# A change to a kernel

A Trainium2 kernel in raw Bass. Each change is traced through the code before it is run; then its result is given, and at the end why.

## The inputs

From the reference program:

~~~python
D_MODEL = 1024
BATCH = 1
SEQ = 256
DEPTH = 2
CTX_LEN = 256
GRID_W = 64
N_HEADS = 16
HEAD_DIM = D_MODEL // N_HEADS
D_FF = 2816
N_MIXERS = 2
NA_KH_MAX = 8
NA_KW = 16
NA_QC = 16
NA_KBW = 2 * NA_KW
CONV_W = 3
ROPE_BASE = 10000.0
N_MOD = 9
N_NA_LAYERS = (DEPTH + N_MIXERS - 1) // N_MIXERS
N_CONV_LAYERS = DEPTH // N_MIXERS
DN_ALPHA = (2.0 * DEPTH) ** 0.25
DN_BETA = (8.0 * DEPTH) ** -0.25
LN_EPS = 1e-6
N_META = 16
CHUNK = 128
PAD = CHUNK
ROPE_THETA = 10000.0
EPS = 1e-6
LB_FLOOR = 1e-30
RET_HEADS = 4
RET_DK = 128
RET_DV = 256
HG_HEADS = 8
HG_DK = 128
HG_DV = 128
DA_HEADS = 8
DA_DH = 64
DA_DV = 2 * DA_DH
N_BRANCH = 3
BRANCH_WIDTH = 1024
Q_BLOCK = 128
MASK_VALUE = -1e30
RET_QK_W = RET_HEADS * RET_DK
RET_V_W = RET_HEADS * RET_DV
HG_K_W = HG_HEADS * HG_DK
HG_V_W = HG_HEADS * HG_DV
DA_QK_W = DA_HEADS * 2 * DA_DH
DA_V_W = DA_HEADS * DA_DV
IN_WIDTH = sum(IN_SPLITS)
F32 = jnp.float32
_drawn_inputs = setup_inputs
def setup_inputs(seed=0):
    out = dict(first_inputs(seed))
    for name, value in second_inputs(seed + 1).items():
        if name != "x":
            out[name + "_2"] = value
    return out
def setup_inputs(seed=0):
    import zlib
    import numpy as np
    out = dict(_drawn_inputs(seed))
    spreads = {}
    factors = {'na_rpb': 26.951,
     'hg_lb_2': 13.119,
     'da_subln_g_2': 4.827,
     'norm_ffn_g_2': 2.842,
     'ffn_conv_b_2': 5.51,
     'norm_final_g_2': 8.114}
    for name, (base, spread) in spreads.items():
        noise = np.random.default_rng([zlib.crc32(name.encode()), seed]).standard_normal(out[name].shape)
        drawn = base * np.exp(spread * noise) if base else spread * noise
        out[name] = jnp.asarray(drawn.astype(out[name].dtype))
    for name, factor in factors.items():
        out[name] = (out[name] * factor).astype(out[name].dtype)
    return out
~~~

## The kernel

This version passes the check below. Parts that the changes do not touch are left out, as marked.

~~~python
from contextlib import ExitStack
import math
import numpy as np
import concourse.bass as bass
from concourse import mybir
F32 = mybir.dt.float32
F32R = mybir.dt.float32r
I32 = mybir.dt.int32
ALU = mybir.AluOpType
ACT = mybir.ActivationFunctionType
AX = mybir.AxisListType
P = 128
D = 1024
KT = D // P
F = 2816
FT = F // P
SEQ = 256
CTX = 256
N_META = 16
T1 = SEQ + CTX
T2 = N_META + SEQ
DEPTH = 2
PW = 512
UW = 256
NSLOT = 4
SHALLOW = ((0, 4), (4, 4))
DEEP = ((0, 4), (4, 4), (8, 4), (12, 4), (16, 3), (19, 3))
ADA = DEPTH * 9 * D // PW
# ... lines 29 to 36 stand in the diff
RH = 4
HH = 8
DH = 8
ALPHA = (2.0 * DEPTH) ** 0.25
EPS = 1e-6
IN_W = 13312
TURN = 4
CHUNKS = ((0, 128), (128, 128), (256, 16))
LEVELS = (1, 2, 4, 8, 16, 32, 64)
NEG = -1e30
COLS = {}
_at = 0
for _name, _n in (("c", 2 * KT), ("ada_b", DEPTH * 9 * KT), ("ln_g", DEPTH * 3 * KT), ("ln_b", DEPTH * 3 * KT),
                  ("mix_g", DEPTH * KT), ("ffn_g", DEPTH * KT), ("final_g", KT), ("sc_w", 3 * KT),
                  ("conv_w", DEPTH * 3 * 2 * FT), ("conv_b", DEPTH * 2 * FT), ("hg_lb", DEPTH * KT),
                  ("subln", DEPTH), ("lam", DEPTH * 4)):
    COLS[_name] = _at
    _at += _n
NCOL = _at
C1 = {"ident": 0, "rot": 128, "cos": 256, "sin": 512, "colmask": 768, "fold": 832}
NC1 = 840
C2 = {"rot_r": 0, "rot_d": 128, "cos_r": 256, "sin_r": 528, "cos_d": 800, "sin_d": 1072,
# ... lines 59 to 67 left out
def first_constants():
# ... lines 69 to 79 left out
    for p in range(P):
# ... lines 81 to 84 left out
        if p % 32 < 2 * TURN:
# ... lines 86 to 118 left out
def gemm_steps(w):
    steps = []
    def add(name, units, src, layer=0, t0=0, T=SEQ, kch=SHALLOW, unroll=False):
        steps.append(dict(name=name, units=units, src=src, layer=layer, t0=t0, T=T, kch=kch, unroll=unroll))
    def plain(ap, col0=0):
        v = ap.rearrange("(k p) n -> p k n", p=P)
        def src(u, k0, nk):
            n0 = (nk + 1) // 2
            return [(v[:, k0 + a:k0 + b, bass.ds(col0 + UW * u, UW)], slice(a, b), slice(0, UW))
                    for a, b in ((0, n0), (n0, nk))]
        return src
    def paired(ap, first, second):
        v = ap.rearrange("(k p) n -> p k n", p=P)
        def src(u, k0, nk):
            return [(v[:, k0:k0 + nk, bass.ds(at + P * u, P)], slice(0, nk), slice(x * P, (x + 1) * P))
                    for x, at in enumerate((first, second))]
        return src
    for layer in range(DEPTH):
        for r in range(3):
            T = T1 if (layer, r) == (0, 0) else SEQ
            if r != 1:
                half = 0 if r == 0 else 1
                add("glu", FT, paired(w["ffn_w_in"][layer, half], 0, F), layer, T=T, unroll=(layer, r) == (0, 0))
                add("res", 4, plain(w["ffn_w_out"][layer, half]), layer, T=T, kch=DEEP)
                steps[-1]["r"] = r
            elif layer == 0:
# ... lines 145 to 149 left out
                add("res", 4, plain(w["na_w_out"][0]), layer)
                steps[-1]["r"] = r
            else:
                add("cgate", 8, paired(w["sc_w_in"][0], D, 2 * D), layer)
                add("bgate", 4, plain(w["sc_w_in"][0], 0), layer)
                add("res", 4, plain(w["sc_w_out"][0]), layer)
                steps[-1]["r"] = r
            steps[-1]["norm"] = True
    for layer in range(DEPTH):
# ... lines 159 to 185 left out
    U, S = 0, 0
    for s in steps:
        s["U0"], s["S0"] = U, S
# ... lines 189 to 191 left out
def part_hosts():
    return [S0 + x // group * group * n // parts for S0, n, parts, group in ADA_HOSTS for x in range(parts)]
HOST = part_hosts()
def ada_parts(S):
    return [A for A in range(ADA_PARTS) if HOST[A] == S] if isinstance(S, int) else ()
def turn_of(A):
    return 1 + A // (4 * TURN)
def turn_host(t):
    return HOST[4 * TURN * t - 1] + (2 if t in ON_DVE else 0)
RPB_W = 128
def two_block_kernel(nc, w, tokens, meta, cols_d, const1_d, const2_d, rpb_d, rpb_skew, out_d):
    steps, n_chunks = gemm_steps(w)
    ctx = ExitStack()
    with ctx:
# ... lines 206 to 219 left out
        raw = R.take("raw", [P, NSLOT, 4, UW])
        high = R.take("high", [P, NSLOT, 4, UW], F32R)
        low = R.take("low", [P, NSLOT, 4, UW], F32R)
# ... lines 223 to 235 left out
        A = Region(common_end)
# ... lines 237 to 243 left out
        GU = Region(inner).take("GU", [P, 4, T1])
        A2 = Region(inner)
        TC = A2.take("TC", [P, KT, T1])
        TQ = A2.take("TQ", [P, KT, T1])
        E1 = Region(A.at)
        e1_at = (A.at + 31) // 32 * 32
        SG = E1.take("SG", [P, 2, T1])
        SC0 = 2 * (TURN - 1)
        SCW = E1.take("SCW", [P, KT, SC0 + 32])
        adarow = E1.take("adarow", [P, T1])[:]
        acc2 = E1.take("acc2", [P, PW])[:]
        ONEW = E1.take("ONEW", [P, 2 * TURN + 31])
        silu = E1.take("silu", [P, 2 * KT])
        e1_end = E1.at
        A3 = Region(inner)
        raw0 = A3.take("raw0", [P, 4 * ADA_FIRST, 4, UW])
        scf = A3.take("scf", [P, 4 * 2 * KT])
        parts_at = [Region(at).take(f"part{q}", [P, 4, UW]) for q, at in enumerate(
            [inner + 4 * T1 * f for f in (FT + 20, FT + 18, FT + 16, 20, 18, 16)]
            + [common_end + 4 * T1 * f for f in (0, 2, 4, 6, KT + 1, KT + 3, KT + 5)]
            + [inner + 4 * T1 * (2 * FT - 2), inner, inner + 4 * T1 * 2])]
        acc3 = Region(common_end + 4 * T1 * (2 * KT - 1)).take("acc3", [P, PW])[:]
        ROWS, TAIL, TOP = range(6, 13), 13, (14, 15)
# ... lines 267 to 273 stand in the diff
            part_slot.append(min(part_room(HOST[A]), key=lambda q: used.get(q, -1)))
        def ada_acc(t, x):
            if x == 3:
                return acc3 if t in (5, 6) else adarow
            return acc2 if x == 2 else (RS if t < 5 else SG)[:, x, :]
        A4 = Region(inner)
        NQ = A4.take("NQ", [P, KT, SEQ])
        NK = A4.take("NK", [P, KT, T1])
        NV = A4.take("NV", [P, 4, D])
        NVT = A4.take("NVT", [P, KT, T1])
        TBZ = A4.take("TBZ", [P, NH * 6 * GRID_W + CTX])
        TB = TBZ[:, 0:NH * 6 * GRID_W].rearrange("p (h j c) -> p h j c", j=6, c=GRID_W)
        NT = Region(A4.at - 4 * (NH * 6 * GRID_W + CTX) - 4 * KT * T1)
        SB = NT.take("SB", [P, 4, T1])
        PT = NT.take("PT", [P, 4, T1])
        SB2 = Region(e1_at).take("SB2", [P, 2, T1])
        nst = A4.take("nst", [P, 6, 4])
        A5 = Region(inner + 2 * 4 * FT * T1 // 2)
        UP = A5.take("UP", [P, KT, SEQ + 2])
        CV = A5.take("CV", [P, KT, SEQ])
        A5.at = max(A5.at, e1_end)
        con2 = Region(arena // 32 * 32 - 4 * NC2 - 32).take("con2", [P, NC2])
        B = Region(common_end)
# ... lines 297 to 333 left out
        s_raw = [sem(f"raw_slot{q}_loaded") for q in range(NSLOT)]
# ... lines 335 to 338 left out
        s_chunk = sem("chunks_multiplied")
# ... lines 340 to 354 left out
        s_mod = sem("ada_columns_ready")
# ... lines 356 to 376 left out
        for s in steps:
            s["act0"], s["mid0"], s["hid0"], s["gb0"], s["part0"] = act, mid, hid, gb, parts
            s["wide"] = s["name"] in ("glu", "res") and s["T"] == SEQ
            act += (2 if s["name"] == "glu" and s["wide"] else ACTS.get(s["name"], 0)) * s["units"]
            mid += (2 if s["name"] == "glu" and s["wide"] else MIDS.get(s["name"], 0)) * s["units"]
            parts += (3 if s["name"] == "res" and s["wide"] else 0)
# ... lines 383 to 390 left out
        def slot_of(s, p, c):
            return (len(s["kch"]) * p + c) % NSLOT
        def ahead(s, i, p):
            nch = len(s["kch"])
            for c in range(nch):
                S = s["S0"] + 2 * nch * i + nch * p + c + NSLOT
                nk = s["kch"][c + NSLOT][1] if c + NSLOT < nch else 4
                yield S, slot_of(s, p, c), nk, not isinstance(S, int) or S < n_chunks
# ... lines 399 to 416 left out
                        after(u)
            if not s.get("begun"):
                two(0, True)
            if rolled(s):
                with eng.Fori(1, s["units"] // 2) as i:
                    two(i)
            else:
                for i in range(1, s["units"] // 2):
                    two(i)
        for s in steps:
            name = s["name"]
            s["crossed"] = s is steps[0] or name in ("glu", "v", "cgate") or bool(s.get("after_rms"))
        def finished(s, u):
            late = s["crossed"] and isinstance(u, int) and u == 0
            return s["S0"] + len(s["kch"]) * (u + 1) + 4 + late
        def unit_of(S):
            s = next(s for s in reversed(steps) if s["S0"] <= S)
            return s["U0"] + (S - s["S0"]) // len(s["kch"])
        def previous(A):
            return next((B for B in range(A - 1, -1, -1) if part_slot[B] == part_slot[A]), None)
        issue = []
        for A in range(ADA_PARTS):
# ... lines 439 to 444 stand in the diff
            return [A for A in range(ADA_PARTS) if issue[A] == S] if isinstance(S, int) else ()
        sum_after = {turn_host(t): t for t in ON_DVE}
# ... lines 447 to 452 stand in the diff
            return ap.rearrange("p a t -> p (a t)")
        def bc(ap, n):
            return bass.AP(ap.tensor, ap.offset, [ap.ap[0], [0, n], *ap.ap[1:]])
        def sm(name, c=0):
            names = ("ag", "ag_", "gate", "gate_", "xg", "xb", "ab", "ab_", "lbm0", "lbm1", "olb0", "olb1",
                     "sub", "lam", "t0", "t1", "t2", "t3")
            at = names.index(name + "_" * c) * KT
            return small[:, at:at + KT]
        def smcol(name, n, c=0, w=1):
            names = ("ag", "ag_", "gate", "gate_", "xg", "xb", "ab", "ab_", "lbm0", "lbm1", "olb0", "olb1",
                     "sub", "lam", "t0", "t1", "t2", "t3")
            return small[:, bass.ds(names.index(name + "_" * c) * KT + n, w)]
        turns_done, pairs_done = [0], [0]
        SUM_BANK, VAR_BANK, COL_BANK, ROW_BANK = 4, 5, 5, 6
        def bank(p, j, n=1):
            return PS[:, 2 * p + j:2 * p + j + n, :]
        def ones_pair(b, src, T, v):
            for k in (2 * v, 2 * v + 1):
                last = nc.tensor.matmul(PS[:, b, 0:T], ones[:], src[:, k, 0:T], start=(k == 0), stop=(k == KT - 1))
            return last
        def keep_busy(pe, n, bank=2):
            for _ in range(n):
# ... lines 475 to 511 left out
        s_no_low = sem("na_out_low")
# ... lines 513 to 629 left out
        def values_pe(pe, s, n):
# ... lines 631 to 634 left out
            else:
                pe.wait_ge(s_free, s["U0"] + 2)
# ... lines 637 to 791 left out
        def da_pe(pe, s, U_end, early):
# ... lines 793 to 816 left out
            def outs(u):
# ... lines 818 to 830 left out
                for c, (k0, kw) in enumerate(CHUNKS):
# ... lines 832 to 835 left out
            def transposes(u):
# ... lines 837 to 839 left out
                for c in range(DA[u][1] + 1):
                    k0, kw = CHUNKS[c]
                    last = nc.tensor.transpose(PS[0:kw, 4, c * P:(c + 1) * P], MG[:, u % 2, k0:k0 + kw], ident)
# ... lines 843 to 867 left out
        def da_act(act, layer, early_split, early_gate):
# ... lines 869 to 877 left out
            for t in range(DU + 7):
# ... lines 879 to 907 left out
                if t in DA_FILLS:
                    x = DA_FILLS.index(t)
                    if x % 2:
                        act.wait_ge(s_chunk, merge_step(layer, 2)["S0"] + x + 5)
# ... lines 912 to 923 left out
        def merge_step(layer, n):
            return next(s for s in steps if s["name"] == "mgate" and s["layer"] == layer and s["n"] == n)
# ... lines 926 to 1307 left out
        def na_rope_pe(pe, i):
            q, k = (next(s for s in steps if s["name"] == x)["U0"] for x in "qk")
            pe.wait_ge(s_free, (k if i < 4 else q) + i % 4 + 3)
            pe.wait_ge(s_mod, turns_done[0])
# ... lines 1312 to 1318 left out
        def na_values_pe(pe, h):
# ... lines 1320 to 1322 left out
            else:
                pe.wait_ge(s_free, next(s for s in steps if s["name"] == "k")["U0"] + 2)
# ... lines 1325 to 1334 left out
            rot = RS[:, i % 2, :].rearrange("p (a t) -> p a t", a=2)
            dve.wait_ge(s_nrot, i + 1)
            nc.vector.tensor_tensor(rot, PS[:, COL_BANK, :].rearrange("p (a t) -> p a t", a=2), sin,
                                    ALU.mult).then_inc(s_nr1, 1)
        def na_rope_dve(dve, i):
            x, rot = na_tiles(i), RS[:, i % 2, :].rearrange("p (a t) -> p a t", a=2)
            if i < KT - 1:
                na_sin_dve(dve, i)
            dve.wait_ge(s_nr1, i + 1)
            dve.wait_ge(s_nrc, i + 1)
            nc.vector.tensor_tensor(x, x, rot, ALU.add).then_inc(s_nr2, 1)
        def na_bias_dve(dve, heads):
            dve.wait_ge(s_bias, 16 * 12)
            tb = TB[:, heads, :, :].rearrange("p h j c -> p (h j) c")
            colmask = con1[:, C1["colmask"]:C1["colmask"] + GRID_W]
            nc.vector.tensor_tensor(tb, tb, bc(colmask, 6 * (heads.stop - heads.start)), ALU.add)
        def na_pe(pe, U_end):
            pe.wait_ge(s_free, U_end + 1)
            def copied(u):
                pe.wait_ge(s_nc, u + 1 - (u + 3) // 4)
                if u:
                    pe.wait_ge(s_ncd, (u + 3) // 4)
            for j in range(NU // 2 + 3):
                if j == 1:
                    pe.wait_ge(s_nvc, KT)
                    pe.wait_ge(s_mod, ADA // TURN)
                    na_rope_pe(pe, KT - 1)
                    pe.wait_ge(s_nr1, KT)
                if j < NU // 2:
                    hp, qt = j // 2, j % 2
                    if j % 4 == 0:
                        pe.wait_ge(s_nr2, KT // 2 + hp // 2 + 1)
                    if j >= 2:
                        pe.wait_ge(s_nm, 2 * j - 2)
                    for hl in range(2):
                        r = slice(64 * hl, 64 * hl + 64)
                        nc.tensor.matmul(PS[:, score_bank(2 * j + hl), :], NQ[r, hp, qt * P:(qt + 1) * P],
                                         NK[r, hp, :], start=True, stop=True).then_inc(s_ns, 1)
                if 2 <= j < NU // 2 + 2:
                    if j == 2:
                        pe.wait_ge(s_free, U_end + 2)
                    for u in (2 * j - 4, 2 * j - 3):
                        pe.wait_ge(s_nwd if u % 2 else s_nw, u // 2 + 1)
                        if u >= 2:
                            copied(u - 2)
                        for c in range(4):
                            last = nc.tensor.transpose(PS[:, 2 + u % 2, c * P:(c + 1) * P],
                                                       sb(u)[:, c * P:(c + 1) * P], ident)
                        last.then_inc(s_nt, 1)
                if j >= 3:
                    v = j - 3
                    hp, qt = v // 2, v % 2
                    copied(2 * v + 1)
                    if qt == 0 and hp >= 2:
                        pe.wait_ge(s_no_low, hp - 1)
# ... lines 1390 to 1462 left out
        def na_low(dve, hp):
            dve.wait_ge(s_no_high, hp + 1)
            nc.vector.tensor_tensor(XL[:, hp, 0:SEQ], PS[:, 6 + hp % 2, 0:SEQ], XH[:, hp, 0:SEQ].bitcast(F32),
                                    ALU.subtract).then_inc(s_no_low, 1)
# ... lines 1467 to 1506 left out
                                        ALU.subtract).then_inc(s_rxl, 1)
            for k in range(KT):
                out = s_rmod if m < 4 else s_modd_final
                nc.vector.scalar_tensor_tensor(TN[:, k, :], H[:, k, :], col(name, layer * KT + k),
                                               RS[:, 1, 0:T2], ALU.mult, ALU.mult).then_inc(out, 1)
                if m < 4 and k >= 2 and k % 2 == 0:
                    low_pair(k // 2 - 1)
            if m < 4:
                low_pair(3)
        block = ctx.enter_context(nc.Block())
        @block.sync
        def _(sp):
            def ada_src(n, c):
                layer, i = divmod(n, ADA // DEPTH)
                v = w["ada_w"][layer].rearrange("(k p) n -> p k n", p=P)
                return [v[:, 2 * c + x, PW * i:PW * i + PW] for x in range(2)]
            def load(dst, loaded, parts):
                for src, ks, ns in parts:
                    sp.dma_start(dst[:, ks, ns], src).then_inc(loaded, 16)
            def load_ada(dst, loaded, n, c):
                for x, src in enumerate(ada_src(n, c)):
                    d = dst[:, 2 * x:2 * x + 2, :].rearrange("p a n -> p (a n)")
# ... lines 1529 to 1534 stand in the diff
                    else:
                        sp.wait_ge(s_ada, parts_done(before, False))
                elif slot in ROWS:
                    sp.wait_ge(s_chunk, steps[1]["S0"] + 4)
                elif slot == TAIL:
                    sp.wait_ge(s_chunk, steps[2]["S0"] + 4)
                elif slot in TOP:
                    sp.wait_ge(s_res, KT + 4)
                elif slot > 2:
                    sp.wait_ge(s_ada, 4 * ADA_FIRST)
                load_ada(parts_at[slot], s_part[slot], ADA_FIRST + A // 4, A % 4)
            def load_unit(s, u, p, S0):
                for c, (k0, nk) in enumerate(s["kch"]):
                    S, slot = S0 + c, slot_of(s, p, c)
                    if not isinstance(S, int) or S >= NSLOT:
                        sp.wait_ge(s_low, S + 1)
                    load(raw[:, slot], s_raw[slot], s["src"](u, k0, nk))
                    for A in issued_after(S):
                        load_part(A)
            def load_crossed(s):
                for c, (k0, nk) in enumerate(s["kch"]):
                    for u in range(2):
                        S = s["S0"] + 2 * c + u
                        if S >= NSLOT:
                            sp.wait_ge(s_low, S + 1)
                        if S > 1:
                            load(raw[:, 2 * c + u], s_raw[2 * c + u], s["src"](u, k0, nk))
# ... lines 1562 to 1569 left out
            for s in steps:
# ... lines 1571 to 1573 left out
                if rolled(s):
                    with sp.Fori(1 if s["crossed"] else 0, s["units"] // 2) as i:
                        for p in range(2):
                            load_unit(s, 2 * i + p, p, s["S0"] + nch * (2 * i + p))
                else:
                    for u in range(2 if s["crossed"] else 0, s["units"]):
                        load_unit(s, u, u % 2, s["S0"] + nch * u)
            sp.wait_ge(s_modd_final, KT)
            sp.dma_start(out_d, TN[:, :, N_META:T2]).then_inc(s_out, 16)
            sp.wait_ge(s_out, 16)
        @block.tensor
        def _(pe):
            for _ in range(4):
                pe.sem_inc(s_chunk, 1)
            norms = rmss = 0
            def ada_part(n, c):
                t, x = divmod(n, TURN)
# ... lines 1591 to 1595 left out
                else:
# ... lines 1597 to 1601 left out
                    rows, first, final = ROW_BANK + t % 2, x == 0, x == TURN - 1
# ... lines 1603 to 1610 left out
            def ada_sum(t):
                pe.wait_ge(s_adak, parts_done(4 * TURN * t - 1, True))
                pe.wait_ge(s_adarow, t - 1)
                for x in range(TURN):
                    last = nc.tensor.matmul(PS[32 * x:32 * x + 32, ROW_BANK + t % 2, :],
                                            ONEW[:, 2 * (TURN - x) - 1:2 * (TURN - x) + 31], ada_acc(t, x),
                                            start=True, stop=True)
                last.then_inc(s_adasum, 1)
            def ada_columns(t):
                pe.wait_ge(s_adarow, t + 1)
                if t:
                    pe.wait_ge(s_mod, t)
# ... lines 1623 to 1626 left out
                turns_done[0] = t + 1
                ada_fold().then_inc(s_adacols, 1)
            def ada_fold():
                for j in range(4):
                    last = nc.tensor.matmul(PS[:, COL_BANK, 2 * TURN * j:2 * TURN * (j + 1)],
                                            adarow[:, j * P:(j + 1) * P], con1[:, C1["fold"]:C1["fold"] + 2 * TURN],
# ... lines 1633 to 1650 left out
            def early_chunk(s, x):
                u, c = divmod(x, 2)
                S, b = s["S0"] + x, early_bank(s["n"], u)
# ... lines 1654 to 1656 left out
                elif c == 0:
                    pe.wait_ge(s_free, s["U0"] + u + (2 if s["n"] == 1 else 1))
# ... lines 1659 to 1662 left out
                        out = PS[:, b + j, s["t0"]:T2]
                        nc.tensor.matmul(out, wh, xh, start=(c == 0 and k == 0), stop=False)
                        nc.tensor.matmul(out, wh, xl, start=False, stop=False)
                        last = nc.tensor.matmul(out, wl, xh, start=False, stop=(c == 1 and k == 3))
                last.then_inc(s_chunk, 1)
            def early_piece(s, i):
                f, c = divmod(i, 2)
                u, j = divmod(f, 2)
                x = 2 * u + c
                pe.wait_ge(s_low, s["S0"] + x + 5)
                if c == 0 and f:
                    pe.wait_ge(s_fill, 4 * s["layer"] + f)
                for k in range(4):
                    wh, wl = high[:, x, k, j * P:(j + 1) * P], low[:, x, k, j * P:(j + 1) * P]
                    xh, xl = NHh[:, 4 * c + k, s["t0"]:T2], NHl[:, 4 * c + k, s["t0"]:T2]
                    out = PS[:, 6, s["t0"]:T2]
                    nc.tensor.matmul(out, wh, xh, start=(c == 0 and k == 0), stop=False)
                    nc.tensor.matmul(out, wh, xl, start=False, stop=False)
                    last = nc.tensor.matmul(out, wl, xh, start=False, stop=(c == 1 and k == 3))
                if j:
                    last.then_inc(s_chunk, 1)
                elif c:
# ... lines 1685 to 1692 stand in the diff
                    mh, ml = (XH, XL) if (s["layer"] == 0 and s["r"] == 1) else (GH, GL)
                elif name in ("store", "gate", "forget", "mgate", "conv"):
                    mh, ml = NHh, NHl
                elif name == "branch":
                    mh, ml = OH, OL
                elif name == "add":
                    mh, ml = (NHh, NHl) if len(s["kch"]) == 2 else (G2H, G2L)
                def rows_ready(u, c, k_end):
                    if not rolled(s) and u:
                        return
                    if name == "branch":
                        pe.wait_ge(s_tail_low, pair_first(s["layer"], s["n"]) + 2 * c + 2)
                    if len(s["kch"]) > 2:
                        pe.wait_ge(s_hl, s["hid0"] + 2 - FT + k_end)
                    if name == "add" and len(s["kch"]) == 2:
                        pe.wait_ge(s_yl, 2 * s["layer"] + c + 1)
                    if name == "res" and s["r"] == 1 and s["layer"]:
                        pe.wait_ge(s_hl, s["hid0"] + 2 * c)
                def gemm_unit(u, p, S, slot0, only=None):
                    kch = s["kch"]
                    for c, (k0, nk) in enumerate(kch):
                        if only is not None and c != only:
                            continue
                        first_rows = isinstance(u, int) and u == 0 and s["crossed"]
                        at = S + c if only is None else s["S0"] + 2 * c + u
                        pe.wait_ge(s_low, at + 5)
                        rows_ready(u, c, k0 + nk)
                        if c == 0:
                            pe.wait_ge(s_free, s["U0"] + u + 1)
                            if name == "mgate" and s["n"] == 2 and u == 3:
                                pe.wait_ge(s_oln, half_first(s["layer"], 2) + 1)
                        slot = (slot0 + c) % NSLOT if only is None else 2 * c + u
                        order = [(j, k) for j in range(2) for k in range(nk)]
# ... lines 1726 to 1738 stand in the diff
                            begin, end = k0 + k == 0, c == len(kch) - 1 and k == nk - 1
                            if wide(s, u):
                                two = bank(p, j).rearrange("p a (x n) -> p (a x) n", x=2)
                                both = (XX if mh is XH else GG)[:, :, k0 + k, 0:T]
                                if begin:
                                    nc.tensor.matmul(two, wh, both, start=True, stop=False)
                                    last = nc.tensor.matmul(out, wl, xh, start=False, stop=False)
                                else:
                                    nc.tensor.matmul(out, wl, xh, start=False, stop=False)
                                    last = nc.tensor.matmul(two, wh, both, start=False, stop=end)
                                continue
                            nc.tensor.matmul(out, wh, xh, start=begin, stop=False)
                            nc.tensor.matmul(out, wh, xl, start=False, stop=False)
                            last = nc.tensor.matmul(out, wl, xh, start=False, stop=end)
                        last.then_inc(s_chunk, 1)
                        for A in ada_parts(at):
                            if turn_of(A) not in ON_DVE:
                                ada_part(ADA_FIRST + A // 4, A % 4)
                        if isinstance(S, int) and S + c in sum_after:
                            ada_sum(sum_after[S + c])
                        if not rolled(s) and c == 0 and u in s.get("pairs", ()):
                            na_rope_pe(pe, s["pairs"][u])
                        if not rolled(s) and c == 1 and u in s.get("halves", ()):
                            na_values_pe(pe, s["halves"][u])
                def sum_pair(v):
                    pe.wait_ge(s_acc, 5 * (norms + 1))
                    nc.tensor.matmul(PS[:, SUM_BANK, 0:T], ones[:], row_acc(T), start=True, stop=False)
                    pe.wait_ge(s_free, s["U0"] + v + 3)
                    return ones_pair(SUM_BANK, X, T, v)
                U_end, nch = s["U0"] + s["units"], len(s["kch"])
                if s.get("norm") and norms == 0:
                    pe.wait_ge(s_ones, 1)
                if s["crossed"]:
                    for c in range(2):
                        for u in range(2):
                            gemm_unit(u, u, s["S0"], 0, c)
                            if s is steps[0] and (u, c) == (0, 0):
                                for q in range(4):
                                    ada_part(3, q)
                if rolled(s):
                    with pe.Fori(1 if s["crossed"] else 0, s["units"] // 2) as i:
                        for p in range(2):
                            gemm_unit(2 * i + p, p, s["S0"] + nch * (2 * i + p), slot_of(s, p, 0))
                else:
                    for u in range(s.get("begun", 0), s["units"]):
                        if u > 1 or not s["crossed"]:
                            gemm_unit(u, u % 2, s["S0"] + nch * u, slot_of(s, u % 2, 0))
                        if s["U0"] + u - 1 in turn_unit:
                            ada_columns(turn_unit.index(s["U0"] + u - 1))
                        if s.get("at") == 9216 and u == 1:
                            lambda_pe(pe, s["layer"])
                        if s.get("at") == 7168 and u == 0:
                            pe.wait_ge(s_lame, s["layer"] + 1)
                        if s.get("values") is not None and u < 3:
                            values_pe(pe, s, u)
                        if u in s.get("rope", ()):
                            rope_pe(pe, s, s["rope"][u], s["U0"] + u + 2)
# ... lines 1796 to 1802 stand in the diff
                        ones_pair(VAR_BANK, TQ, T, v)
                    for v in (2, 3):
                        pe.wait_ge(s_sqp, 2 * norms + v - 1)
                        last = nc.tensor.matmul(PS[:, VAR_BANK, 0:T], ones[:], TQ[:, 2 * v, 0:T], start=False,
                                                stop=(v == 3))
                    last.then_inc(s_var, 1)
                    norms += 1
                    keep_busy(pe, 2)
                    pe.wait_ge(s_rdev, norms)
                    keep_busy(pe, 3)
                    if norms == 6:
                        for v in range(4):
                            rms_pe_pair(pe, rmss, v)
                        rmss += 1
                        keep_busy(pe, 2)
                        pe.wait_ge(s_rrd, rmss)
                        keep_busy(pe, 4)
                if s.get("rms"):
                    pe.wait_ge(s_free, U_end + 2)
                    keep_busy(pe, 2)
                    rms_pe_pair(pe, rmss, 3)
                    rmss += 1
                    if rmss < 5:
# ... lines 1826 to 1840 left out
        def _(act):
            norms = rmss = 0
            def split_high(S, slot, nk):
                act.wait_ge(s_raw[slot], 8 * (S - slot) + 32)
                act.wait_ge(s_chunk, S + 1)
                nc.scalar.copy(high[:, slot, 0:nk, :], raw[:, slot, 0:nk, :]).then_inc(s_high, 1)
# ... lines 1847 to 1849 left out
                    T = T1 if m < 2 else SEQ
                    nc.scalar.copy(XH[:, k:k + 2, 0:T], TQ[:, k:k + 2, 0:T]).then_inc(s_xh, 2)
            def x_high_tiles(m, T):
                for k in range(KT):
                    act.wait_ge(s_modd, KT * m + k + 1)
                    for c in range(T // SEQ):
                        t = slice(c * SEQ, (c + 1) * SEQ)
                        last = nc.scalar.activation(XH[:, k, t], TQ[:, k, t], ACT.Identity,
                                                    bias=sm("ab", c)[:, k:k + 1])
                    last.then_inc(s_xh, 1)
            def residual_rows(m, T):
                for k in range(KT):
                    if k % 4 == 0:
                        act.wait_ge(s_std, 2 * m + k // 4 + 1)
                    nc.scalar.activation(X[:, k, 0:T], TC[:, k, 0:T], ACT.Identity, bias=sm("xb")[:, k:k + 1],
                                         scale=sm("xg")[:, k:k + 1]).then_inc(s_res, 1)
            def log_exp_set():
                nc.scalar.preload_act_table_set("natural_log_exp_and_others")
            rows_due = None
            act.wait_ge(s_tokens, 16)
            cin = cols[:, COLS["c"]:COLS["c"] + 2 * KT]
            nc.scalar.activation(scf[:, 0:2 * KT], cin, ACT.Sigmoid).then_inc(s_silu, 1)
# ... lines 1872 to 1880 stand in the diff
                if s["n"] == 2:
                    act.wait_ge(s_fill, 4 * s["layer"] + 2 * u + 2)
                    room = merge_room(2, u)
                    nc.scalar.activation(room, room, ACT.Sigmoid).then_inc(s_act, 1)
                    return
                if s["n"] == 1 and u == 0:
                    room = merge_room(1, 0)
                    act.wait_ge(s_logits, s["layer"] + 1)
                    nc.scalar.activation(room, room, ACT.Sigmoid).then_inc(s_act, 1)
                    return
                b = early_bank(s["n"], u)
                act.wait_ge(s_chunk, s["S0"] + 2 * u + 6)
                nc.scalar.activation(merge_room(s["n"], u), PS[:, b:b + 2, 0:T2], ACT.Sigmoid).then_inc(s_act, 1)
            def early_logits(s):
                b = early_bank(1, 0)
                act.wait_ge(s_chunk, s["S0"] + 6)
                nc.scalar.copy(merge_room(1, 0), PS[:, b:b + 2, 0:T2]).then_inc(s_logits, 1)
            for n_step, s in enumerate(steps):
                name, T = s["name"], s["T"]
                def epilogue(u, p):
                    U = s["U0"] + u
                    done = finished(s, u)
                    if name == "glu" and wide(s, u):
                        act.wait_ge(s_chunk, done)
                        ps = bank(p, 0, 2).rearrange("p a (x n) -> p a x n", x=2)
                        nc.scalar.copy(gate_sums(p), ps[:, :, 1, :]).then_inc(s_act, 1)
                    elif name == "glu":
                        act.wait_ge(s_hl, s["hid0"] + u + 1)
                        act.wait_ge(s_chunk, done)
                        nc.scalar.activation(SG[:, p:p + 1, 0:T], bank(p, 0)[:, :, 0:T],
                                             ACT.Sigmoid).then_inc(s_act, 1)
                    elif name == "cgate":
                        act.wait_ge(s_chunk, done)
                        act.wait_ge(s_free, U + 1)
                        nc.scalar.copy(SG[:, p:p + 1, 0:T], bank(p, 0)[:, :, 0:T]).then_inc(s_act, 1)
                    elif name in ("gate", "mgate"):
                        act.wait_ge(s_chunk, done)
# ... lines 1918 to 1920 left out
                    elif name == "forget":
                        act.wait_ge(s_chunk, done)
# ... lines 1923 to 1926 left out
                    elif name == "conv":
                        if not isinstance(u, int) or u:
                            conv_high(u - 1, 1 - p)
                        act.wait_ge(s_chunk, done)
# ... lines 1931 to 1939 left out
                def second(u, p):
                    U = s["U0"] + u
# ... lines 1942 to 1957 left out
                    elif name == "add":
                        rms_act_pair(act, rmss, u, s["U0"] + 4)
                if name == "cgate":
                    act.wait_ge(s_hl, s["hid0"] + 2)
                if name in ("res", "add"):
# ... lines 1963 to 1984 left out
                behind(act, s, split_high, epilogue, second, between, after if "at" in s or "halves" in s else None)
# ... lines 1986 to 1988 left out
                    level_exps(act, s["layer"], 0)
                if s.get("norm"):
                    m = norms
# ... lines 1992 to 2006 left out
                    norms += 1
                    if norms == 6:
# ... lines 2009 to 2037 left out
        def _(dve):
# ... lines 2039 to 2043 left out
            norms = rmss = 0
# ... lines 2045 to 2048 left out
            def split_low(S, slot, nk):
                dve.wait_ge(s_high, S + 1)
                nc.vector.tensor_tensor(low[:, slot, 0:nk, :], raw[:, slot, 0:nk, :],
                                        high[:, slot, 0:nk, :].bitcast(F32), ALU.subtract).then_inc(s_low, 1)
                for A in ada_parts(S - NSLOT if isinstance(S, int) else S):
                    if turn_of(A) in ON_DVE:
                        ada_accumulate(A)
            def ada_accumulate(A):
                t, x, c = turn_of(A), A // 4 % TURN, A % 4
# ... lines 2058 to 2089 left out
            def norm_vectors(m):
                if m < 5:
                    dve.wait_ge(s_mod, (6 * (m + 1) + 3) // TURN + 1)
# ... lines 2093 to 2132 left out
            def ada_rows(t):
                if t in ON_DVE:
                    dve.wait_ge(s_adasum, t - ON_DVE[0] + 1)
                else:
                    dve.wait_ge(s_ada, parts_done(4 * TURN * t - 1, False))
# ... lines 2138 to 2140 left out
            def ada_turns(U):
                if U in turn_unit:
                    ada_rows(turn_unit.index(U))
                if U - 1 in turn_unit:
                    ada_modulation(turn_unit.index(U - 1))
            def ada_modulation(t):
                dve.wait_ge(s_adacols, t + 1)
                ada_biased(t, slice(0 if t else 1, TURN, 1 if t else 2)).then_inc(s_mod, 1)
            def ada_biased(t, panels):
                parts = PS[:, COL_BANK, 0:8 * TURN].rearrange("p (j x c) -> p c x j", j=4, c=2)
                at = slice(4 * TURN * t, 4 * TURN * (t + 1))
                bias = col("ada_b", 4 * TURN * t, 4 * TURN).rearrange("p (x j) -> p x j", j=4)
# ... lines 2153 to 2156 left out
            nc.vector.memset(epsc[:], EPS)
            nc.vector.memset(ones[:], 1.0).then_inc(s_ones, 1)
            nc.vector.memset(SCW[:], 0.0).then_inc(s_sc4, 1)
            dve.wait_ge(s_silu, 1)
            dve.wait_ge(s_sc4, 1)
            cin = cols[:, COLS["c"]:COLS["c"] + 2 * KT].rearrange("p (c k) -> p c k", c=2)
            sig = scf[:, 0:2 * KT].rearrange("p (c k) -> p c k", c=2)
            for c in range(2):
                nc.vector.tensor_tensor(SCW[:, :, SC0 + c], cin[:, c, :], sig[:, c, :], ALU.mult).then_inc(s_sc4, 1)
            link(nc.vector.tensor_tensor(silu[:], cols[:, COLS["c"]:COLS["c"] + 2 * KT], scf[:, 0:2 * KT], ALU.mult))
            link(nc.vector.memset(ONEW[:], 0.0))
            link(nc.vector.memset(ONEW[:, 2 * TURN - 1:2 * TURN], 1.0))
            dve.wait_ge(s_ada, 2 * TURN)
            nc.vector.tensor_copy(adarow, PS[:, ROW_BANK, :]).then_inc(s_row0, 1)
            dve.wait_ge(s_col0, 1)
            ada_biased(0, slice(0, TURN, 2)).then_inc(s_mod0, 1)
            dve.wait_ge(s_mod0, 1)
            first_columns(0)
            dve.wait_ge(s_tokens, 48)
            modulated(0, X, T1)
            split_low(0, 0, 4)
            x_low(0, 0, T1)
# ... lines 2179 to 2192 stand in the diff
                if s["n"] == 2:
                    dve.wait_ge(s_fill, 4 * s["layer"] + 2 * u + 2)
                else:
                    dve.wait_ge(s_act, s["act0"] + u + 1)
                dve.wait_ge(s_free, s["U0"] + u + 2)
                dve.sem_inc(s_free, 1)
            for n_step, s in enumerate(steps):
                name, T = s["name"], s["T"]
                if name == "cgate":
                    nc.vector.memset(UP[:, :, 0:SEQ + 2:SEQ + 1], 0.0)
                def epilogue(u, p):
                    U = s["U0"] + u
                    done = finished(s, u)
                    if name == "glu" and wide(s, u):
                        sums = gate_sums(p)
                        dve.wait_ge(s_act, s["act0"] + 2 * u + 1)
                        nc.vector.tensor_tensor(sums, sums, bank(p, 0, 2)[:, :, 0:T], ALU.add).then_inc(s_free, 1)
                    elif name == "glu":
                        glu_hidden(u, p)
                    elif name == "res":
                        dve.wait_ge(s_chunk, done)
                        if u == 0:
                            dve.wait_ge(s_res, KT * (norms + 1))
# ... lines 2216 to 2231 left out
                    elif name in ("q", "k", "v"):
                        dve.wait_ge(s_chunk, done)
# ... lines 2234 to 2255 left out
                    elif name == "bgate":
                        dve.wait_ge(s_chunk, done)
# ... lines 2258 to 2261 left out
                    elif name == "store":
                        dve.wait_ge(s_chunk, done)
# ... lines 2264 to 2276 left out
                    elif name == "branch":
                        dve.wait_ge(s_chunk, done)
# ... lines 2279 to 2286 left out
                    elif name == "add":
                        dve.wait_ge(s_chunk, done)
# ... lines 2289 to 2336 left out
                def after(u):
                    if s["S0"] <= HOST[-1] + 8:
                        ada_turns(s["U0"] + u)
                    if name == "res" and u == 1:
                        norm_vectors(norms)
# ... lines 2342 to 2353 left out
                behind(dve, s, split_low, epilogue, second, between, None if rolled(s) else after,
                       rotate if "pairs" in s else None)
                if s is steps[0]:
                    dve.wait_ge(s_mod, 2)
# ... lines 2358 to 2361 left out
                if s.get("norm"):
                    m = norms
# ... lines 2364 to 2372 left out
                    if m < 5:
                        dve.wait_ge(s_mod, (6 * (m + 1) + 5) // TURN + 1)
# ... lines 2375 to 2398 left out
                    norms += 1
                    if norms == 6:
# ... lines 2401 to 2418 left out
        def _(pool):
# ... lines 2420 to 2445 left out
            def add_rows(s, n):
                acc = row_acc(s["T"])
                for k in range(1, 6):
                    if k != 3 and k != 5:
                        pool.wait_ge(s_free, s["U0"] + k // 2 + 3)
# ... lines 2451 to 2461 left out
            norms = rmss = 0
            for s in steps:
                U_end = s["U0"] + s["units"]
                if s.get("norm"):
                    add_rows(s, norms)
                    norms += 1
# ... lines 2468 to 2478 left out
                if s["name"] == "res" and s["layer"] == 0 and s["r"] == 0:
# ... lines 2480 to 2490 left out
                if s["name"] == "res" and s["layer"] == 1 and s["r"] == 2:
# ... lines 2492 to 2534 left out
~~~

## The check

Each version is built for the chip and then run in the instruction-level simulator with its race detector on. The run must end, and the outputs must be finite and agree with the reference within bounds. A version can fail by a data race, a semaphore race, a deadlock, NaN or inf, wrong values, a read of memory that it has not written, or a refusal by the build. The simulator fills memory that was never written with NaN and refuses most reads of bytes that still belong to an earlier tile.

## Change 1, to the kernel above

~~~diff
--- before.py
+++ after.py
@@ -29,8 +29,8 @@
 ADA_FIRST = 4
 FIRST_PLACE = (0, 2, 1, 3)
 ADA_PARTS = 4 * (ADA - ADA_FIRST)
-ADA_HOSTS = ((2, 16, 32, 4), (18, 11, 16, 1), (30, 11, 16, 1), (46, 9, 16, 1), (56, 9, 16, 1), (66, 9, 16, 1),
-             (76, 8, 16, 2))
+ADA_HOSTS = ((4, 16, 32, 4), (20, 10, 16, 1), (31, 10, 16, 1), (46, 9, 16, 1), (56, 9, 16, 1), (69, 13, 16, 1),
+             (150, 20, 8, 4), (218, 16, 8, 4))
 ON_DVE = range(3, 8)
 NH, HD = 16, 64
 GRID_W, GRID_H = 64, SEQ // 64
@@ -267,7 +267,7 @@
         def part_room(S):
             if S < 44:
                 return range(6) if S < 32 else (0, 1, 3, 4) if S < 36 else (0, 3)
-            return ROWS if S < 68 else (TAIL, *TOP)
+            return (TAIL, *TOP) if 68 <= S < 144 else ROWS
         part_slot = []
         for A in range(ADA_PARTS):
             used = {q: B for B, q in enumerate(part_slot)}
@@ -439,6 +439,8 @@
             before = previous(A)
             first = 3 + max(0, A - 1) if HOST[A] < 44 else 52 + (HOST[A] - 46) if HOST[A] < 68 else 75
             due = HOST[before] + 8 if before is not None else first
+            if HOST[A] >= 144:
+                due = max(due, HOST[A] + 1 + A % 4)
             issue.append(max([due] + issue[-1:]))
         assert all(at <= HOST[A] + 8 for A, at in enumerate(issue))
         def issued_after(S):
@@ -447,6 +449,7 @@
         def parts_done(A, dve):
             return sum((turn_of(B) in ON_DVE) == dve for B in range(A + 1)) + (0 if dve else 4 * ADA_FIRST)
         turn_unit = [None] + [unit_of(turn_host(t)) for t in range(1, ADA // TURN)]
+        turn_unit[6] = steps[2]["U0"]
         def col(name, n=0, w=1):
             return cols[:, bass.ds(COLS[name] + n, w)]
         def flat(ap):
@@ -1529,6 +1532,8 @@
                     sp.dma_start(d, src).then_inc(loaded, 16)
             def load_part(A):
                 slot, before = part_slot[A], previous(A)
+                if HOST[A] >= 144:
+                    sp.wait_ge(s_chunk, next(s["S0"] for s in reversed(steps) if s["S0"] <= HOST[A]) + 4)
                 if before is not None:
                     if turn_of(before) in ON_DVE:
                         sp.wait_ge(s_adak, parts_done(before, True))
@@ -1685,8 +1690,6 @@
                     last.then_inc(s_filled, 1)
             for n_step, s in enumerate(steps):
                 name, T, t0 = s["name"], s["T"], s["t0"]
-                if name == "res" and s["layer"] == 0 and s["r"] == 1:
-                    pe.wait_ge(s_no_low, KT)
                 if name in ("glu", "q", "k", "v", "cgate"):
                     mh, ml = XH, XL
                 elif name == "res":
@@ -1726,13 +1729,15 @@
                         if first_rows:
                             order = [(j, k) for k in range(nk) for j in range(2)]
                         for j, k in order:
-                            if isinstance(at, int) and at == 1 and (j, k) == (1, 0):
+                            if isinstance(at, int) and at == 1 and (j, k) == (0, 2):
                                 ada_columns(0)
                             out = bank(p, j)[:, :, t0:T].rearrange("p a n -> p (a n)")
                             if name in ("glu", "v", "cgate") and (first_rows if s["crossed"] else rolled(s) or not u) and j == 0:
                                 pe.wait_ge(s_xl, KT * norms + k0 + k + 1)
                             if s.get("after_rms") and (first_rows if s["crossed"] else rolled(s) or not u) and j == 0 and k % 2 == 0:
                                 pe.wait_ge(s_rxl, 4 * (rmss - 1) + (k0 + k) // 2 + 1)
+                            if name == "res" and s["r"] == 1 and not s["layer"] and u == 0 and j == 0:
+                                pe.wait_ge(s_no_low, k0 + k + 1)
                             wh = high[:, slot, k, j * P:(j + 1) * P]
                             wl = low[:, slot, k, j * P:(j + 1) * P]
                             xh, xl = mh[:, k0 + k, t0:T], ml[:, k0 + k, t0:T]
@@ -1796,7 +1801,7 @@
                 if s.get("norm"):
                     sum_pair(3).then_inc(s_sum, 1)
                     keep_busy(pe, 3)
-                    if norms == 0:
+                    if norms in (0, 3):
                         pe.wait_ge(s_mod, sum(U is None or U + 1 < U_end for U in turn_unit))
                     for v in range(2):
                         pe.wait_ge(s_sq, 4 * norms + v + 1)
@@ -1872,9 +1877,9 @@
             split_high(0, 0, 4)
             split_x_high(0, (0, 2))
             split_high(1, 1, 4)
+            split_high(2, 2, 4)
             split_x_high(0, (4, 6))
-            for S in range(2, NSLOT):
-                split_high(S, S, 4)
+            split_high(3, 3, 4)
             def early_high(x, s):
                 split_high(s["S0"] + NSLOT + x, x, 4)
             def early_sigmoid(u, s):
@@ -2179,14 +2184,14 @@
             x_low(0, 1, T1)
             split_low(1, 1, 4)
             ada_rows(0)
+            split_low(2, 2, 4)
             ada_modulation(0)
             dve.wait_ge(s_mod, 1)
             first_columns(1)
             modulated(1, X, T1)
             x_low(0, 2, T1)
             x_low(0, 3, T1)
-            for S in range(2, NSLOT):
-                split_low(S, S, 4)
+            split_low(3, 3, 4)
             def early_low(x, s):
                 split_low(s["S0"] + NSLOT + x, x, 4)
             def early_free(u, s):
~~~

### Trace

1. The hunks, in order.
 - `ADA_HOSTS`: moves the chunks that host the 128 ada parts (`HOST`, `turn_host`).
 - `part_room`: parts hosted at 144 or later take `ROWS` slots 6..12.
 - `issue`: such parts are issued no earlier than `HOST[A] + 1 + A % 4`.
 - `turn_unit[6]`: forced to `steps[2]["U0"]`.
 - `load_part`: new `s_chunk` wait on the queue of `sp`.
 - `res` of layer 0, r 1: the wait `s_no_low >= KT` is removed; a per-k wait is added later.
 - `gemm_unit`: `ada_columns(0)` moves from (1, 0) to (0, 2) of chunk 1.
 - Norm: the `s_mod` wait before `VAR_BANK` also applies at `norms == 3`.
 - ACT and DVE prologues: the split of chunk 2 moves earlier.

2. Hosts by hand. `ADA` = 2·9·1024/512 = 36, so `ADA // TURN` = 9 turns, 0 to 8, and `ADA_PARTS` = 128. The rule is `S0 + x // group * group * n // parts`.
 - Turns 1 and 2: 4, 6, ..., 18, four parts each.
 - Turn 3: 20..29. Turn 4: 31..40. Turn 5: 46..54. Turn 6: 56..64. Turn 7: 69..81.
 - Turn 8: 150, 160, 218, 226, four parts each.
 The part counts are 32 + 5·16 + 16 = 128, as needed.

3. Where these chunks lie. `glu` has 22 units of 2 chunks: 0..43. `res` has 4 units of 6: 44..67. The attention steps are left out, but `HOST[A] >= 144` fits 24 chunks for q, k and v (68..91), then `res` 92..99, `glu` 100..143, `res` 144..167, layer 1 `glu` 168..211 and `res` 212..235. Turn 8 therefore begins in the last `res` of layer 0 and ends in the first `res` of layer 1. Whatever the exact split, 150 and later follow the first attention's projections.

4. Does the issue assertion hold? A=6 reuses the slot of A=0: 4 + 8 = 12, against 14. A=63 follows A=61 in a two-slot room: 39 + 8 = 47, against 48. A=96 gets 75 against 77, A=99 gets 69 + 8 = 77 against 79, and A=111 gets 78 + 8 = 86 against 89. Turn 8's parts get at most host + 4 from the new line: A=112..115 give 151..154, all at most 158. With four parts per host and seven slots, A=119 reuses the slot of host 150: 158, then the new floor 164, against 168. The assertion holds in the cases tried.

5. Are the `ROWS` bytes free for turn 8? `mh, ml = ... else (GH, GL)` in the `res` steps of r 0 and r 2, and the new wait is for the `S0` of that `res` plus 4. `s_chunk` starts at 4, so every chunk of the preceding `glu` is finished. The region's names are left out; the printed wait is the same form as the one for `steps[1]`. No fault shows.

6. `turn_unit`: turn 1 unit 5, turn 2 unit 9, turn 3 (31) unit 15, turn 4 (42) unit 21, turn 5 (56) unit 24. Turn 6 would be unit 25 and is forced to 26; turn 7 (83) comes at unit 33; turn 8 (226) comes at 90 + 14//6 = 92. For turn 6, `ada_rows` runs after unit 26 and `ada_columns` when the PE is at unit 27. Can turn 7's accumulation overwrite SG before `ada_sum(6)` has read it? Its first part has host 69 and runs at `split_low(73)`, behind `split_high(73)`, which waits `s_chunk >= 74`: chunk 69 is complete. `ada_sum(6)` is issued after chunk 66, and the Trainium skill states that matmuls start and complete in program order. That closes it. `adarow` as turn 7's fourth accumulator starts at host 78, split 82, well after `ada_modulation(6)` has waited for `s_adacols >= 7`.

7. The norm wait. At `norms == 0`, `U_end` = 26 and the units below 25, unit 24 included (24 + 1 < 26), plus the `None` entry make 6; turns 0 to 5 are modulated by then. At `norms == 3`, `U_end` = 94 and unit 92 + 1 = 93 < 94, so the wait is for 9. DVE runs `ada_modulation(8)` after unit 93 and the PE runs `ada_columns(8)` at unit 93. This closes, provided that execution gets there.

8. Who else waits on `s_mod`? `norm_vectors(m)` waits `(6 * (m + 1) + 3) // TURN + 1`: 3, 4, 6, 7, 9 for m = 0..4. The later wait is 3, 5, 6, 8, 9. At m = 3, only 8 is needed before turn 8, and 9 is needed only at m = 4, in layer 1, r 1. These agree with the new schedule.

9. The remaining waiter is in `na_pe`, which the diff does not touch:
 `if j == 1: pe.wait_ge(s_nvc, KT)` then `pe.wait_ge(s_mod, ADA // TURN)`.
 Its value is 9. Is 9 reachable at that point? `s_mod` rises once per turn, in `ada_biased(0 ...).then_inc(s_mod, 1)` inside `ada_modulation(t)`; the early half of turn 0 goes to `s_mod0`. `ada_columns(t)` waits `s_mod >= t`, which fits exactly one increment per turn. Before the change turn 8 was hosted at 76..83, inside the projections, so 9 was reached.

10. Now `ada_modulation(8)` waits `s_adacols >= 9`, whose last increment is `ada_fold()` in `ada_columns(8)`, an instruction of the PE at unit 93. `ada_parts(at)` also puts the turn's matmuls on the PE behind chunks 150 to 226. All of these follow `na_pe` in the PE's own instruction stream: the `res` of the attention consumes `s_no_low`, derived from `na_pe`'s scores, and it comes before chunk 150. At `na_pe`, j = 1, `s_mod` can reach only 8 (turns 0 to 7). The PE waits for 9 and cannot issue what leads to 9. The call site of `na_pe` is left out, but `s_ns`, which starts the softmax chain, is incremented there, so it cannot come after that `res`.

11. Remaining places. The per-k `s_no_low >= k0 + k + 1` covers k = 0..7 for unit 0 over both chunks, before each tile's first use, and later units follow in order. `ada_columns(0)` at (0, 2) waits `s_adarow >= 1`; DVE's `ada_rows(0)` precedes `split_low(2)` and needs no later PE work. `split_high(2)` needs only its load and `s_chunk >= 3`, which the initial 4 meets; moving it ahead of `split_x_high(0, (4, 6))` closes no cycle. The turn 8 group stays open in bank 6 (`ROW_BANK + 0`) while `glu` uses banks 0..3 and the norms 4 and 5, so no printed line clears it.

12. Weighing. The reshuffled early turns and the reuse of `ROWS` show no earlier fault in the printed lines. The stale `s_mod >= 9` in `na_pe` is met on every schedule, in layer 0's attention, and nothing can satisfy it. The forecast is a hang: the PE waits at the second pair of scores, and the other engines stall behind it.

Verdict before the run: it deadlocks (chance of passing: 3 in 100).

### Result

The version deadlocked.

~~~text
DeadlockException: Deadlock detected!
simulate(): machine quiescent with 41 timeline(s) still parked — deadlock:
  core 0 I-19023: parked on SemWait { wait: SyncWait { sync_type: semaphore, id: 172, ant_name: Some("na_biased_and_max"), wait_mode: sem_ge_imm, wait_value: Some(1), wait_reg: None }, receive_overhead_ns: 8 }
  core 0 I-23086: parked on SemWait { wait: SyncWait { sync_type: semaphore, id: 167, ant_name: Some("na_rotated"), wait_mode: sem_ge_imm, wait_value: Some(8), wait_reg: None }, receive_overhead_ns: 7 }
[cut]
~~~

## Trying a fix

Step 9 found it. DVE's parked `na_rotated >= 8` is `na_sin_dve`'s `s_nrot >= i + 1` at i = 7; its producer, `na_rope_pe(pe, KT - 1)`, stands behind the PE's `s_mod >= 9`. The repair must count only turns already folded; the printed message is cut before any PE entry.

~~~diff
--- before.py
+++ after.py
@@ -1361,5 +1361,5 @@
                 if j == 1:
                     pe.wait_ge(s_nvc, KT)
-                    pe.wait_ge(s_mod, ADA // TURN)
+                    pe.wait_ge(s_mod, turns_done[0])
                     na_rope_pe(pe, KT - 1)
                     pe.wait_ge(s_nr1, KT)
~~~

`turns_done[0]` is 8 when `na_pe` is traced, since turn 7 folds at unit 34 and turn 8 only at unit 93. Every earlier use of `COL_BANK` stays guarded, and DVE reaches 8 before the attention. No other printed wait asks for 9 before turn 8. The risk is what the hang hid: turn 8's parts in `ROWS`, its open group in bank 6, or a left-out line that assumes all turns done. The fix likely passes. Chance of passing: 77 in 100.

The patched version passed the check.

The run confirms that, with the wait at `turns_done[0]`, no deadlock remains and the outputs agree with the reference; the patched version was not run on a chip. The patch cures the fault and gives up no part of the change. The new line asks for the same count that `na_rope_pe` asks for directly after it, so it adds no order. The 8, and the units behind it, rested on left-out lines. So did the reading of the message in the try: the message names no engine, and neither the definition of `s_nrot` nor the call of `na_sin_dve` at i = 7 is printed.

## Why change 1 failed

The rule, from the code: an engine cannot wait for an increment that depends on its own later instructions. Before the change, `(76, 8, 16, 2)` put turn 8 at chunks 76 to 83, ahead of `na_pe`, so the total of all turns was a reachable count there. A chip would hang too, since the Trainium skill lists unsatisfiable semaphore waits as a cause of hangs (not run).

The trace in hindsight. The forecast was right. Steps 9 and 10 decided it. Step 9 has two slips that do not change the forecast. `na_pe` is not the only remaining waiter, because the printed `na_rope_pe` also holds `pe.wait_ge(s_mod, turns_done[0])`, the count that the repair uses. The increment of `s_mod` is on `ada_biased(t, ...)`; the call written with a literal 0, in the DVE prologue, raises `s_mod0`. Step 3's layout of q, k and v and step 10's place of the `na_pe` call rested on left-out lines; the result fits both. Step 5's reading of the `ROWS` bytes also lacked the region's names, and the patched version, which keeps that reuse, supports it in the simulator only. No second fault showed.

To carry over. When a change moves a producer to a later place in an engine's stream, look up every wait on its semaphore, including waits in untouched helpers that use the final total, and check that the value is reachable at that place.
